# Two-layer hybrid trunk: differential attention, gated linear attention and squared-ReLU MLPs

A Trainium2 kernel in Tile, and a series of changes to it. Each change is traced through the code, then its result is given.

Layer 0 runs eight heads of differential attention over nine query blocks each, with the next head's projection interleaved as a generator. Layer 1 uses four heads of gated linear attention. After each mixer, an output projection and a squared-ReLU MLP follow; the MLP's up and down products use seven block products in place of eight, with every operand split into a high and a low F32R part. SBUF tiles share numbered slots, PSUM is one tile of eight banks chosen by hand, and intermediate results pass through DRAM tiles such as `osp` and `xd`. Semaphores are generated from the order in which the code reads and writes each tile, so that order decides what a read sees.

## The inputs

The reference program's inputs, by name, type and shape:

~~~text
x: float32 [1, 1024, 1024]
meta_tokens: float32 [16, 1024]
mix_norm_w: float32 [2, 1024]
attn_w_in: float32 [1, 1024, 3072]
attn_lambda: float32 [1, 4, 64]
attn_subln_w: float32 [1, 128]
attn_w_out: float32 [1, 1024, 1024]
gla_w_in: float32 [1, 1024, 3088]
gla_w_gate_up: float32 [1, 16, 512]
gla_gate_bias: float32 [1, 512]
gla_norm_w: float32 [1, 256]
gla_w_out: float32 [1, 1024, 1024]
mlp_norm_w: float32 [2, 1024]
mlp_w_up: float32 [2, 1024, 4096]
mlp_w_down: float32 [2, 4096, 1024]
final_norm_w: float32 [1024]
~~~

## The kernel

This version passes the check below. Parts that the changes do not touch are left out, as marked.

~~~python
import math
from contextlib import ExitStack
import concourse.bass as bass
import concourse.tile as tile
from concourse import mybir
from concourse._compat import with_exitstack
F32 = mybir.dt.float32
F32R = mybir.dt.float32r
I32 = mybir.dt.int32
U8 = mybir.dt.uint8
AF = mybir.ActivationFunctionType
ALU = mybir.AluOpType
AX = mybir.AxisListType
P = 128
D = 1024
KT = D // P
NMETA = 16
SEQ = 1024
L = SEQ + NMETA
NH = 8
GH = 4
EPS = 1e-6
LAM0 = 0.2
QUADS = (1, 4, 16)
CH3 = ((0, 348), (348, 346), (694, 346))
CH2 = ((16, 512), (528, 512))
SP_MIXW, SP_MLPW, SP_FINW, SP_SUBW, SP_GB, SP_GNW, SP_N = 0, 16, 32, 40, 41, 45, 47
# ... lines 28 to 33 left out
XB = tuple(range(22, 32)) + tuple(range(34, 40))
HB = (32, 33, 16, 17, 18, 19, 20, 21)
NP = 3
PAIRS = ((0, 3), (1, 4), (2, 5), (6, 7))
KPERM = (0, 1, 2, 6, 3, 4, 5, 7)
CT = ((0, 512), (512, 512))
CTAIL = ((0, 512), (512, 256), (768, 256))
@with_exitstack
def tile_hybrid_trunk(ctx, tc, hT, win, lamp, wout, gwin, gwz, gwup, gwout, wup, wdn, wdl,
# ... lines 43 to 45 left out
    def nm(s):
        uid[0] += 1
        return f"{s}_{uid[0]}"
    cpool = ctx.enter_context(tc.tile_pool(name="cpool", bufs=1))
    spool = ctx.enter_context(tc.tile_pool(name="spool", bufs=1))
    wpool = ctx.enter_context(tc.tile_pool(name="wpool", bufs=2))
    tpool = ctx.enter_context(tc.tile_pool(name="tpool", bufs=4))
    mpool = ctx.enter_context(tc.tile_pool(name="mpool", bufs=2))
    dpool = ctx.enter_context(tc.tile_pool(name="dpool", bufs=1, space=bass.MemoryType.DRAM))
    ppool = ctx.enter_context(tc.tile_pool(name="ppool", bufs=1, space=bass.MemoryType.PSUM))
    def slot(i, name, dt=F32, shape=(P, L)):
        return spool.tile(list(shape), dt, tag=f"s{i}", name=nm(name))
    BANKS = {"pj": 2, "s": 3, "tp": 2, "o": 1}
    PS = ppool.tile([P, 8, 512], F32, name="PS")
    BASE, at = {"pj": 0, "s": 2, "tp": 5, "o": 7}, {}
    def psum(tag):
        i = at.get(tag, 0)
        at[tag] = (i + 1) % BANKS[tag]
        return PS[:, BASE[tag] + i, :]
    cyc = [0]
    ALLB = ["pj", "pj", "s", "s", "s", "tp", "tp", "o"]
    def banks(i, n, w):
        return PS[:, i:i + n, :w]
    def bank_any():
        t = ALLB[cyc[0] % 8]
        cyc[0] += 1
# ... lines 72 to 74 left out
    def tmp(name):
        return tpool.tile([P, 520], F32, tag="tmp", name=nm(name))
    ident = cpool.tile([P, P], F32, name="ident")
    ones = cpool.tile([P, P], F32, name="ones")
    sm = cpool.tile([P, SP_N], F32, name="sm")
    nsd = cpool.tile([P, L], F32, tag="dist", name="nsd")
    one_b = cpool.tile([P, 1], F32, name="one_b")
    nc.scalar.preload_act_table_set("natural_log_exp_and_others")
    nc.vector.memset(one_b, 1.0)
    eps_b = cpool.tile([P, 1], F32, name="eps_b")
# ... lines 85 to 107 left out
    def w_dma(n):
        if n < len(units) and n not in raws:
# ... lines 110 to 114 left out
            raw = wpool.tile([P, KT * P], F32, tag="raw", name=nm("raw"))
# ... lines 116 to 120 left out
    def w_split(n, alloc=None):
# ... lines 122 to 128 left out
        if alloc is None:
            wh = wpool.tile([P, KT * P], F32R, tag="wh", name=nm("wh"))
# ... lines 131 to 138 left out
            wl = wpool.tile([P, KT * P], F32R, tag="wl", name=nm("wl"))
# ... lines 140 to 143 left out
        split[n] = (wh, wl)
    def w_use(ahead=True):
        n = used[0]
        used[0] += 1
# ... lines 148 to 152 left out
        return split[n]
    def mm3(ps, w, wc, xs, c0, n, k0=0, k1=None):
        wh, wl = w
        k1 = len(xs) if k1 is None else k1
# ... lines 157 to 163 left out
    KCOLS = [k * P for k in range(KT)]
    def proj(xs, chunks, evict, bank, done=None, ahead=True, cuts=()):
        w = w_use(ahead)
        for c0, n in chunks:
# ... lines 168 to 177 left out
            yield
    def proj_k(get_x, chunks, evicts, bank, mid=None):
        w = [w_use() for _ in evicts]
        pss = [[bank() for _ in chunks] for _ in evicts]
        for k in range(KT):
            x = get_x(k)
            for u in range(len(evicts)):
                for (c0, n), ps in zip(chunks, pss[u]):
                    for pi, (wi, xi) in enumerate(((0, 0), (1, 0), (0, 1))):
                        nc.tensor.matmul(ps[:, :n], w[u][wi][:, k * P:(k + 1) * P], x[xi][:, c0:c0 + n],
                                         start=k == 0 and pi == 0, stop=k == KT - 1 and pi == 2)
        if mid is not None:
            mid()
        for u, ev in enumerate(evicts):
            for (c0, n), ps in zip(chunks, pss[u]):
                ev(ps, c0, n)
    def split_to(hi, lo, src):
        nc.scalar.copy(hi, src)
        nc.vector.tensor_sub(lo, src, hi.bitcast(F32))
    def drain(g):
        for _ in g:
            pass
    def make_x(h, wcol, sh, sl, s=slice(0, L)):
        xh = slot(sh, "xh", F32R)
        xl = slot(sl, "xl", F32R)
        w = sm[:, wcol:wcol + 1]
        nc.scalar.activation(xh[:, s], h[:, s], AF.Copy, scale=w)
        nc.vector.scalar_tensor_tensor(xl[:, s], h[:, s], w, xh[:, s].bitcast(F32), ALU.mult, ALU.subtract)
        return xh, xl
    def new_acc():
        return cpool.tile([P, L], F32, tag="rs", name=nm("rs"))
    def feed(acc, first, h, chunks):
        for c0, n in chunks:
            if first:
                nc.scalar.activation(acc[:, c0:c0 + n], h[:, c0:c0 + n], AF.Square)
            else:
                q = tmp("sq")
                nc.scalar.activation(q[:, :n], h[:, c0:c0 + n], AF.Square)
                nc.vector.tensor_add(acc[:, c0:c0 + n], acc[:, c0:c0 + n], q[:, :n])
    def finish_rs(acc, chunks, bank, square=False):
        for c0, n in chunks:
            ps = bank()
            nc.tensor.matmul(ps[:, :n], ones, acc[:, c0:c0 + n], start=True, stop=True)
            v = tmp("v")
            r = tmp("r")
            nc.scalar.activation(r[:, :n], ps[:, :n], AF.Ln, bias=eps_b, scale=1.0 / D)
            nc.vector.tensor_scalar(v[:, :n], ps[:, :n], 1.0 / D, EPS, ALU.mult, ALU.add)
            nc.scalar.activation(r[:, :n], r[:, :n], AF.Exp, scale=-0.5)
            nc.vector.tensor_mul(v[:, :n], v[:, :n], r[:, :n])
            nc.vector.scalar_tensor_tensor(v[:, :n], v[:, :n], -0.5, r[:, :n], ALU.mult, ALU.mult)
            nc.vector.scalar_tensor_tensor(acc[:, c0:c0 + n], v[:, :n], 1.5, r[:, :n], ALU.add, ALU.mult)
            if square:
                nc.scalar.activation(acc[:, c0:c0 + n], acc[:, c0:c0 + n], AF.Square)
    def small_rs(ssq, add, cnt, lo, hi):
        w = mpool.tile([P, 16], F32, tag="nrm_w", name=nm("nw"))
        r = mpool.tile([P, 16], F32, tag="nrm_r", name=nm("nr"))
        t = mpool.tile([P, 16], F32, tag="nrm_t", name=nm("nt"))
# ... lines 235 to 249 left out
    for n in range(2):
        raws[n] = wpool.tile([P, KT * P], F32, tag="raw", name=nm("raw"))
        early.append((wpool.tile([P, KT * P], F32R, tag="wh", name=nm("wh")),
                      wpool.tile([P, KT * P], F32R, tag="wl", name=nm("wl"))))
# ... lines 254 to 285 left out
    osp = [dpool.tile([P, 2, L], F32, tag=f"osp{h}", name=f"osp{h}") for h in range(NH)]
    LO, HI = slice(0, 64), slice(64, 128)
    subw = cpool.tile([P, 1], F32, name="subw")
    nlam = cpool.tile([P, 1], F32, name="nlam")
    def ev_scaled(dst, f):
        def ev(ps, c0, n):
            nc.vector.scalar_tensor_tensor(dst[:, c0:c0 + n], ps[:, :n], f, rs[:, c0:c0 + n], ALU.mult, ALU.mult)
        return ev
    def ev_rs(dst):
        def ev(ps, c0, n):
            nc.vector.tensor_mul(dst[:, c0:c0 + n], ps[:, :n], rs[:, c0:c0 + n])
        return ev
    def split_q(h, q):
        b = 16 + 8 * (h % 2)
        Q = [slot(b + c, "Q", F32R) for c in range(2)]
# ... lines 301 to 305 left out
    def split_k(h, k):
        b = 16 + 8 * (h % 2)
        KH = [slot(b + 2 + c, "KH", F32R) for c in range(2)]
        KL = [slot(b + 4 + c, "KL", F32R) for c in range(2)]
# ... lines 310 to 315 left out
    def turn_v(h, v):
        V = slot(16 + 8 * (h % 2) + 6, "V", F32, (P, 8, P))
        Vm = mpool.tile([P, P], F32, tag="vm", name=nm("vm"))
# ... lines 319 to 341 left out
    class Head:
        def __init__(self, h, R):
            self.h, self.R = h, R
            self.sums = mpool.tile([P, 2, 9], F32, tag="sums", name=nm("sums"))
            self.ssq = mpool.tile([P, 9], F32, tag="ssq", name=nm("ssq"))
            self.e, self.pt, self.osb = {}, {}, {}
        def score(self, i):
            if i == 0 and self.h > 0:
                nc.scalar.mul(nsd, nsd, 0.5)
            Q, (KH, KL), sums = self.R["Q"], self.R["K"], self.sums
            nk = NMETA + P * i
            off = 912 if i == 0 else 1024 - P * i
            q0 = 0 if i == 0 else NMETA + P * (i - 1)
            e = [slot(34 + 2 * (i % 3) + c, "e") for c in range(2)]
            st4 = mpool.tile([P, 16], F32, tag="mx", name=nm("mx"))
            mx = st4[:, 0:8].rearrange("p (c j) -> p c j", j=4)
            nmx, rho = st4[:, 8:10], st4[:, 10:12]
            chs = col_chunks(nk)
            for c in range(2):
                for j, (c0, n) in enumerate(chs):
                    ps = psum("s")
                    w = n
                    nc.tensor.matmul(ps[:, :w], Q[c][:, q0:q0 + P], KH[c][:, c0:c0 + w], start=True, stop=False)
                    nc.tensor.matmul(ps[:, :w], Q[c][:, q0:q0 + P], KL[c][:, c0:c0 + w], start=False, stop=True)
                    last = j == len(chs) - 1
                    nc.vector.tensor_tensor_reduce(
                        e[c][:, c0:c0 + n], ps[:, :n], nsd[:, off + c0:off + c0 + n], 1.0,
                        -3.0e38 if j == 0 else mx[:, c, j - 1:j], ALU.add, ALU.max,
                        mx[:, c, 3:4] if last else mx[:, c, j:j + 1])
                nc.vector.tensor_scalar(nmx[:, c:c + 1], mx[:, c, 3:4], -1.0, None, ALU.mult)
                nc.scalar.activation(e[c][:, :nk], e[c][:, :nk], AF.Exp, bias=nmx[:, c:c + 1],
                                     accum_out=sums[:, c, i:i + 1])
                if c == 0:
                    yield
            nc.vector.reciprocal(rho[:, 0:1], sums[:, 1, i:i + 1])
            nc.vector.scalar_tensor_tensor(rho[:, 1:2], sums[:, 0, i:i + 1], nlam, rho[:, 0:1], ALU.mult, ALU.mult)
            nc.vector.scalar_tensor_tensor(e[0][:, :nk], e[1][:, :nk], rho[:, 1:2], e[0][:, :nk],
                                           ALU.mult, ALU.add)
            self.e[i] = e[0]
        def turn(self, i):
            a = self.e.pop(i)
            blocks = [(NMETA + P * b, b) for b in range(i)] + [(0, -1)]
            res = []
            for g in range(0, len(blocks), 4):
                part = blocks[g:g + 4]
                tp = psum("tp")
                pt = tmp("pt")
                w = P * len(part)
                if i == 0:
                    nc.tensor.transpose(tp[:NMETA, :P], a[:, 0:NMETA], ident)
                    nc.scalar.copy(pt[:NMETA, :P], tp[:NMETA, :P])
                else:
                    for j, (c0, b) in enumerate(part):
                        nc.tensor.transpose(tp[:, j * P:(j + 1) * P], a[:, c0:c0 + P], ident)
                    nc.scalar.copy(pt[:, :w], tp[:, :w])
                res += [(pt, j, b) for j, (_, b) in enumerate(part)]
            self.pt[i] = res
        def av(self, i):
            V, Vm = self.R["V"]
            res = self.pt.pop(i)
            o = psum("o")
            n = len(res)
            for d, (pt, j, b) in enumerate(res):
                s = slice(j * P, (j + 1) * P)
                if b < 0:
                    kr = NMETA if i == 0 else P
                    nc.tensor.matmul(o[:, :P], pt[:kr, s], Vm[:kr], start=d == 0, stop=d == n - 1)
                else:
                    nc.tensor.matmul(o[:, :P], pt[:, s], V[:, b, :], start=d == 0, stop=d == n - 1)
            g, lo = (0, 0) if i < 4 else (1, 4)
            if g not in self.osb:
                self.osb[g] = slot((23, 31)[g], "osb", F32, (P, 5, P))
            nc.vector.tensor_copy(self.osb[g][:, i - lo, :], o[:, :P])
            nc.scalar.activation(o[:, :P], o[:, :P], AF.Square, accum_out=self.ssq[:, i:i + 1])
            if i == 3:
                self.norm(0, 4)
            elif i == 8:
                self.norm(4, 9)
# ... lines 420 to 443 left out
    R0 = {}
    def first_ev(ev):
        return lambda ps, c0, n: late.append((ev, ps, c0, n))
    late = []
# ... lines 448 to 466 left out
    lq = mpool.tile([P, 4], F32, tag="lam", name="lq", bufs=1)
# ... lines 468 to 475 left out
    nc.vector.tensor_scalar(subw, sm[:, SP_SUBW:SP_SUBW + 1], 1.0 - LAM0, None, ALU.mult)
    def reload(src, j, base, n=L):
        oh = slot(base[2 * j], "oh", F32R, (P, n))
        ol = slot(base[2 * j + 1], "ol", F32R, (P, n))
# ... lines 480 to 482 left out
    class Cfg:
        def __init__(self, os, hsl, ops, tw):
            self.os, self.hsl, self.ops, self.tw = os, hsl, ops, tw
            self.subs = [(0, 260), (260, 260)] if tw == 520 else [(0, 512)]
# ... lines 487 to 501 left out
    def op_slot(i, name):
        if i == "dist":
            return cpool.tile([P, L], F32R, tag="dist", name=nm(name))
# ... lines 505 to 523 left out
    class OutProj:
        def __init__(self, cfg, osrc, on, hsrc, hm, wcol, kpart):
            self.__dict__.update(locals())
            self.os, self.hs, self.xw, self.X = {}, {}, {}, [None] * 4
# ... lines 528 to 530 left out
        def load_o(self, j):
            self.os[j] = reload(self.osrc[j], j, self.cfg.os, self.on)
# ... lines 533 to 539 left out
        def load_h(self, m):
# ... lines 541 to 543 left out
            self.hs[m] = h
        def run(self, m, w, wc, ks, bank):
            h = self.hs[m]
            if m >= 6:
                self.xw[m] = slot(self.cfg.C[m - 4], "xw")
            for c0, n in self.chunks:
                ps = bank()
                mm3(ps, w, wc, [self.os[k] for k in ks], c0, n)
                nc.vector.tensor_add(h[:, c0:c0 + n], ps[:, :n], h[:, c0:c0 + n])
                if m >= 6:
                    nc.scalar.activation(self.xw[m][:, c0:c0 + n], h[:, c0:c0 + n], AF.Copy, scale=self.wc(m))
                yield
# ... lines 556 to 591 left out
    def up_raw(layer, p):
        cfg = cfgs[layer]
        r = []
        for e in range(2):
            if p % 2 == 0:
                t = wpool.tile([P, KT * P], F32, tag="raw", name=nm("raw"))
            else:
                t = slot(cfg.raw[e], "raw", F32, (P, KT * P))
            nc.sync.dma_start(t, wup[layer, 2 * p + e])
            r.append(t)
        return r
    hm0 = [dpool.tile([P, L], F32, tag=f"hm0{m}", name=f"hm0{m}") for m in range(KT)]
    hm1 = [dpool.tile([P, SEQ], F32, tag=f"hm1{m}", name=f"hm1{m}") for m in range(KT)]
    op0 = OutProj(cfg0, osp, L, [hT[m * P:(m + 1) * P, :] for m in range(KT)], hm0, SP_MLPW, 7)
    def tail0():
        for _ in range(3):
            yield
        for j in range(7):
            op0.load_o(j)
            yield
    R = R0
    prev, turned = [], []
    for h in range(NH):
        hd = Head(h, R)
        R = {}
        fill = att_project(h + 1, R) if h + 1 < NH else tail0()
        for i in range(9):
            prev.append((hd, i))
            sc = hd.score(i)
            for step in "FSFSFAT":
                if step == "T" and len(prev) > 2:
                    turned.append(prev.pop(0))
                    turned[-1][0].turn(turned[-1][1])
                elif step == "S":
                    next(sc, None)
                elif step == "F":
                    next(fill, None)
                elif step == "A" and turned:
                    o, j = turned.pop(0)
                    o.av(j)
    for o, j in turned:
        o.av(j)
    for o, j in prev:
        o.turn(j)
        o.av(j)
    drain(fill)
    drain(op0.partial())
    DORD = (5, 1, 6, 7, 3, 4, 2)
    INTO = {5: (1, 1), 3: (0, 1), 1: (0, 0), 6: (0, 1), 7: (1, 1), 4: (1, 0), 2: (0, 0)}
    WSRC = {5: ("A21", "A22"), 1: ("A11",), 6: (), 7: ("A22",), 3: ("A12",), 4: ("A22",), 2: ("A12",)}
    QUART = ("A11", "A12", "A21", "A22")
    NP2 = 16
    class Down:
        def __init__(self, layer, op, cfg, xd, hook):
# ... lines 646 to 665 left out
            self.xring = list(cfg.os[11:14]) + [cfg.os[15]] + list(cfg.os[7:11]) + list(cfg.os[:7]) + [cfg.os[14]]
        def bank(self, i, mp):
            if self.ns == 2:
                return (0, 4, 2, 6)[mp]
            return ((0, 2, 6, 7), (1, 3, 4, 5))[i in (1, 6, 7, 4)][mp]
# ... lines 671 to 674 left out
        def raw(self, upto, done=None):
            while self.nr < min(upto, len(self.rseq)):
                n = self.nr
                i, h, a = self.rseq[n]
                at = self.raw_place(n)
                if at is None and done is not None and len(self.rawp) >= 2 and self.rawp[-2] >= done:
                    return
                if at is None:
                    self.rawp.append(n)
                    t = wpool.tile([P, KT * P], F32, tag="raw", name=nm("raw"))
                else:
                    t = slot(at, "raw", F32, (P, KT * P))
                if i == 2 and self.ns == 2:
                    nc.sync.dma_start(t, wdl[h])
                else:
                    nc.sync.dma_start(t, wdn[self.layer, QUART.index(a), h])
                self.R[i, h, a] = t
                self.nr += 1
        def raw_of(self, i, j, a):
            return self.R[i, j // 2, a][:, 512 * (j % 2):512 * (j % 2) + 512]
        def w_place(self, n):
# ... lines 696 to 707 left out
        def sum_w(self, upto):
            while self.nsum < min(upto, 80):
                n = self.nsum
                i, j = self.wseq[n]
                if n > self.nw and i in (5, 7, 3) and self.rneed(n) > self.nr:
                    return
                if i in (5, 7, 3):
                    self.raw(self.rneed(n))
                if i == 5:
                    if j % 2 == 0:
                        self.S[j // 2] = slot(self.cfg.ops[j // 2], "S", F32, (P, 2, 512))
                    nc.vector.tensor_add(self.S[j // 2][:, j % 2, :], self.raw_of(5, j, "A21"),
                                         self.raw_of(5, j, "A22"))
                elif i in (7, 3):
                    src = self.raw_of(i, j, WSRC[i][0])
                    nc.vector.tensor_sub(src, src, self.S[j // 2][:, j % 2, :])
                self.nsum += 1
        def make_w(self, upto):
            while self.nw < min(upto, len(self.wseq)):
                n = self.nw
                it = self.wseq[n]
                i = it[0]
                j = it[1] if len(it) == 2 else 4 * it[1] + it[2]
                nr = self.rneed(n)
                self.raw(nr)
                at = self.w_place(n)
                if at is None:
                    self.wp = 1 - self.wp
                    o = wpool.tile([P, KT * P], F32R, tag=("wh", "wl")[self.wp], name=nm("wop"))
                else:
                    o = slot(at, "wop", F32R, (P, KT * P))
                self.sum_w(n + 2)
                if i in (5, 6):
                    src = self.S[j // 2][:, j % 2, :]
                else:
                    src = self.raw_of(i, j, WSRC[i][0])
                split_to(o[:, :512], o[:, 512:], src)
                if i == 1:
                    S = self.S[j // 2][:, j % 2, :]
                    nc.vector.tensor_sub(S, S, src)
                self.W[it] = o
                self.nw += 1
                if j % 2 == 1:
                    self.raw(nr - len(WSRC[i]) + 4, nr - len(WSRC[i]))
        def rneed(self, n):
            i = DORD[n // 16]
            c = sum(8 * len(WSRC[q]) for q in DORD[:n // 16])
            return c + len(WSRC[i]) * ((n % 16) // 2 + 1)
        def dma_x(self, upto):
            while self.nd < min(upto, 112):
                i, kp = self.xseq[self.nd]
                n = self.nd
                if n < 4:
                    at, v = self.cfg.os[14], n % 2
                else:
                    at, v = self.cfg.ops[14 + n // 2 % 2], n % 2
                if at not in self.stage:
                    self.stage[at] = slot(at, "xr", F32, (P, 2, self.tw))
                t = self.stage[at][:, v, :]
                nc.sync.dma_start(t, self.xd[i][kp])
                self.X[i, kp] = t
                self.nd += 1
        def make_x(self, upto):
            tw = self.tw
            while self.nx < min(upto, 112):
                i, kp = self.xseq[self.nx]
                self.dma_x(self.nx + 1)
                o = slot(self.xring[self.nx % 16], "xop", F32R, (P, 2 * tw))
                split_to(o[:, :tw], o[:, tw:], self.X[i, kp])
                self.X[i, kp] = o
                self.nx += 1
                self.dma_x(min(self.nx + 2, 4) if self.nx < 2 else self.nx + 2 if self.nx < 4 else self.nx + 3)
        def lead(self, k):
            if k == 0:
                self.raw(2)
            elif k == 2:
                self.raw(4)
                self.dma_x(2)
            elif k >= 3:
                self.make_w(min(k - 2, 3))
                self.make_x(min(k - 4, 3))
        def mul(self, i, kp, mp, subs, banks, more):
            W = self.W[(i, kp)] if (i, kp) in self.W else self.W[i, mp, kp // 4]
            wc = (mp if (i, kp) in self.W else kp % 4) * P
            X, tw = self.X[i, kp], self.tw
            for q, (wo, xo) in enumerate(((0, 0), (512, 0), (0, tw))):
                for (c0, n), b in zip(subs, banks):
                    nc.tensor.matmul(PS[:, b, :n], W[:, wo + wc:wo + wc + P], X[:, xo + c0:xo + c0 + n],
                                     start=kp == 0 and q == 0 and not more, stop=kp == NP2 - 1 and q == 2,
                                     skip_group_check=more)
        def part(self, e, mp, h, c0=0, n=None):
            c0 += h * self.tw
            return self.acc[4 * (1 - e) + mp][:, c0:c0 + (n or self.tw)]
        def evict(self, i, mp, c0, b, nb, n):
            src = PS[:, b:b + nb, :n]
            if i in self.kept:
                t = tmp("ev")[:, :self.tw]
                nc.scalar.copy(t.rearrange("p (s n) -> p s n", s=nb), src)
                self.adds += [(t, e, mp, h) for e, h in self.kept[i]]
                return
            a = self.part(*(INTO[i][0], mp, INTO[i][1]), c0, nb * n).rearrange("p (s n) -> p s n", s=nb)
            nc.vector.tensor_add(a, src, a)
        def add_kept(self):
            t, e, mp, h = self.adds.pop(0)
            a = self.part(e, mp, h)
            nc.vector.tensor_add(a, a, t)
        def load_acc(self, m, h):
            if m not in self.acc:
                self.acc[m] = slot(self.cfg.acc[m], "hacc")
            nc.sync.dma_start(self.acc[m][:, self.half[h]], self.op.hm[m][:, self.half[h]])
        def run(self):
            ns, subs = self.ns, self.cfg.subs
            t = 0
            for i in DORD[:6]:
                for kp in range(NP2):
                    for mp in range(4):
                        b = self.bank(i, mp)
                        self.mul(i, kp, mp, subs, range(b, b + ns), i in self.more)
                        if kp == NP2 - 1:
                            self.evict(i, mp, 0, b, ns, subs[0][1])
                    if i == 1 and kp < 8:
                        self.load_acc((kp // 2) + 4 * (kp % 2), 1)
                    elif i == 1 and kp < 12:
                        self.load_acc(kp - 4, 0)
                    elif i == 6 and kp < 4:
                        self.load_acc(kp, 0)
                    if self.adds and i in (1, 3) and kp >= (6 if i == 1 else 2):
                        self.add_kept()
                    self.hook(self, i, kp)
                    t += 1
                    self.make_w(t + 6 if t < 72 else t + 4 if t < 92 or ns == 2 else 98 + 2 * (t - 92))
                    self.make_x(min(t + 6 if t < 80 else t + 6 + (t - 79) // 2, self.nx + 2))
            if ns == 2:
                for mp in range(4):
                    for kp in range(NP2):
                        if kp % 4 == 0:
                            self.make_w(96 + 4 * mp + kp // 4 + 4)
                        if mp == 0:
                            self.make_x(96 + kp + 8)
                        b = self.bank(2, mp)
                        self.mul(2, kp, mp, subs, (b, b + 1), False)
                        if kp == NP2 - 1:
                            self.evict(2, mp, 0, b, 2, subs[0][1])
                        self.hook(self, 2, 16 * mp + kp)
            else:
                for s in range(2):
                    sub = [(256 * s, 256)]
                    for j in range(64):
                        kp, mp = (j // 4, j % 4) if s == 0 else (j % 16, j // 16)
                        if s == 0 and mp == 0:
                            self.make_w(96 + kp + 8)
                            self.make_x(96 + kp + 8)
                        b = self.bank((2, 4)[s], mp)
                        self.mul(2, kp, mp, sub, (b,), False)
                        if kp == NP2 - 1:
                            self.evict(2, mp, 256 * s, b, 1, 256)
                        self.hook(self, 2, 64 * s + j)
    PROD = {1: ("A11", "B11"), 2: ("A12", "B21"), 3: ("S4", "B22"), 4: ("A22", "T4"), 5: ("S1", "T1"),
            6: ("S2", "T2"), 7: ("S3", "T3")}
    def up_order(layer):
        if layer == 0:
            lead = [(1, 0), (2, 0), (5, 0)]
            seq = [(6, 0), "rs0", (7, 0), "rs1", (1, 1), "rs2", (4, 0), (2, 1), (3, 0), (6, 1), (5, 1), (7, 1)]
        else:
            lead = [(1, 0), (2, 0), (5, 0), (1, 1), (2, 1), (5, 1)]
            seq = [(6, 0), "rs0", (7, 0), "rs1", (4, 0), (3, 0), (6, 1), (7, 1)]
        for p in range(2, NP2):
            seq += [(1, p), (4, p - 1), (2, p), (3, p - 1), (6, p), (5, p), (7, p)]
        return lead, seq + [(4, NP2 - 1), (3, NP2 - 1)]
    def mlp(layer, op, cfg, hook):
        tw, subs = cfg.tw, cfg.subs
        xd = {i: [dpool.tile([P, tw], F32, tag=f"xd{i}_{p}", name=nm("xd")) for p in range(NP2)] for i in DORD}
        dn = Down(layer, op, cfg, xd, hook)
        ns = len(subs)
        raw, wops, S = {}, {}, {}
        ring = [0]
        first = []
        places = [("w", "wh"), ("w", "wl"), ("w", "wh"), ("w", "wl")] + [("s", i) for i in cfg.wop]
        lead, seq = up_order(layer)
        make = lead + [x for x in seq if not isinstance(x, str)]
        make = [x for x in make if x[1] < 2] + [(i, p) for p in range(2, NP2) for i in (1, 2, 6, 5, 4, 7, 3)]
        made = [0]
        def get_raw(p):
            if p not in raw:
                n = first[0] + p
                raw[p] = raws[n] if n in raws else up_raw(layer, p)
            return raw[p]
        def sums(p, name):
            r0, r1 = get_raw(p)
            a11, a12, a21, a22 = r0[:, :512], r0[:, 512:], r1[:, :512], r1[:, 512:]
            if (p, name) not in S:
                if name == "S1":
                    S[p, name] = a21
                    nc.gpsimd.tensor_add(a21, a21, a22)
                elif name == "S2":
                    S[p, name] = a11
                    nc.gpsimd.tensor_sub(a11, a21, a11)
                elif name == "S3":
                    S[p, name] = a21
                    nc.gpsimd.tensor_sub(a21, a22, a11)
                else:
                    S[p, name] = a12
                    nc.gpsimd.tensor_sub(a12, a12, a11)
            return S[p, name]
        def wop_next():
            if made[0] == len(make):
                return
            i, p = make[made[0]]
            made[0] += 1
            kind, t = places[ring[0] % len(places)]
            ring[0] += 1
            if kind == "w":
                o = wpool.tile([P, KT * P], F32R, tag=t, name=nm("wop"))
            else:
                o = slot(t, "wop", F32R, (P, KT * P))
            r0, r1 = get_raw(p)
            if i == 1:
                sums(p, "S1")
            elif i == 2 and p != 1 and p + 1 < NP2:
                get_raw(p + 1)
            name = PROD[i][0]
            if name[0] == "S":
                src = sums(p, name)
            else:
                src = {"A11": r0[:, :512], "A12": r0[:, 512:], "A22": r1[:, 512:]}[name]
            split_to(o[:, :512], o[:, 512:], src)
            wops[i, p] = o
            if i == 1:
                sums(p, "S2")
            elif i == 5:
                sums(p, "S3")
            elif i == 6:
                sums(p, "S4")
            elif (i, p) == (3, 0):
                get_raw(2)
            elif i == (7 if p > 1 else 4) and 0 < p < NP2 - 1:
                sums(p + 1, "S1")
        def part(ps, o, x, c0, n, kp, start, stop, more):
            xh, xl = x
            for q, (wi, xi) in enumerate(((0, xh), (512, xh), (0, xl))):
                nc.tensor.matmul(ps[:, :n], o[:, wi + kp * P:wi + (kp + 1) * P], xi[:, c0:c0 + n],
                                 start=start and q == 0, stop=stop and q == 2, skip_group_check=more)
        def early():
            first.append(used[0])
            for _ in range(3):
                wop_next()
        op.rest(early)
        X = op.X
# ... lines 956 to 961 left out
        def product(i, p, k0=0, k1=4):
            o, b = wops[i, p], bank_of(i, p)
            for si, (c0, n) in enumerate(subs):
                for kp in range(k0, k1):
                    part(PS[:, b + si, :], o, X[kp][PROD[i][1]], c0, n, kp, kp == 0 and i in (1, 2, 5),
                         kp == 3, i not in (1, 2, 5))
        C = {}
        f, g = slice(0, tw), slice(tw, 2 * tw)
        def flat(ap):
            return ap.rearrange("p (s n) -> p s n", s=ns)
        def gate(p, e, half, src=None):
            c = flat(C[p][e][:, half])
            nc.vector.scalar_tensor_tensor(c, c if src is None else src, 0.0, flat(rs2[:, half]), ALU.max, ALU.mult)
            h = C[p][e][:, half]
            due.append((t + 1, lambda: nc.scalar.activation(h, h, AF.Square)))
        def spill_pair(p):
            C0, C1 = C.pop(p)
            sub = nc.vector.tensor_sub
            T1, T2, T3, T4 = [tmp("T")[:, :tw] for _ in range(4)]
            sub(T1, C0[:, g], C0[:, f])
            nc.sync.dma_start(xd[5][p], T1)
            nc.sync.dma_start(xd[1][p], C0[:, f])
            sub(T3, C1[:, g], C0[:, g])
            nc.sync.dma_start(xd[7][p], T3)
            sub(T2, C1[:, g], T1)
            nc.sync.dma_start(xd[6][p], T2)
            nc.sync.dma_start(xd[3][p], C1[:, g])
# ... lines 989 to 991 left out
        def after(i, p):
            if p not in C:
                C[p] = [slot(cfg.C[2 * (p % 2) + e], "C") for e in range(2)]
            C0, C1 = C[p]
            ps = banks(bank_of(i, p), ns, subs[0][1])
            add = nc.vector.tensor_add
            if i == 1:
                nc.scalar.copy(flat(C0[:, f]), ps)
            elif i == 6:
                nc.scalar.copy(flat(C0[:, g]), ps)
            elif i == 7:
                nc.scalar.copy(flat(C1[:, g]), ps)
                add(flat(C1[:, g]), banks(bank_of(5, p), ns, subs[0][1]), flat(C1[:, g]))
                pend.append((p, 1, g))
            elif i == 2:
                add(flat(C0[:, f]), ps, flat(C0[:, f]))
                pend.append((p, 0, f))
            elif i == 4:
                gate(p, 1, f, ps)
            elif i == 3:
                add(flat(C0[:, g]), ps, flat(C0[:, g]))
                gate(p, 0, g)
            if rs_done[0]:
                while pend:
                    gate(*pend.pop(0))
            if i == 3:
                due.append((t + 2, lambda: spill_pair(p)))
            settle(t)
        due = []
        def settle(now):
            ready = [d for d in due if d[0] <= now]
            due[:] = [d for d in due if d[0] > now]
            for _, d in ready:
                d()
        pend, rs_done = [], [False]
        free = iter((4, 5, 4) if ns == 2 else (6, 7))
        def rs_bank():
            return PS[:, next(free), :]
        for _ in range(len(lead) - 3):
            wop_next()
        for kp in range(4):
            for i, p in lead:
                product(i, p, kp, kp + 1)
        t = 0
        for n, (i, p) in enumerate(lead):
            after(i, p)
            if n < 3:
                wop_next()
        ahead = 7
        t = len(lead)
        for x in seq:
            if isinstance(x, str):
                c0 = 512 * int(x[2])
                finish_rs(rs2, [(c0, min(512, 2 * tw - c0))], rs_bank)
                rs_done[0] = c0 + 512 >= 2 * tw
            else:
                product(*x)
                after(*x)
                t += 1
                for _ in range(2):
                    if made[0] < t + ahead:
                        wop_next()
                if t >= 7 * NP2 - 8:
                    dn.lead(t - 7 * NP2 + 8)
        settle(t + 2)
        used[0] += NP2
        dn.run()
    hsp = [dpool.tile([P, SEQ], F32, tag=f"hsp{m}", name=f"hsp{m}") for m in range(KT)]
    xs0 = {}
    nacc = [None]
    def to_x(dn, m, h):
        s = dn.half[h]
        if m not in xs0:
            xs0[m] = (slot(XB[2 * m], "xh", F32R), slot(XB[2 * m + 1], "xl", F32R))
        if nacc[0] is None:
            nacc[0] = new_acc()
        a, (xh, xl) = dn.acc[m], xs0[m]
        w = sm[:, SP_MIXW + 8 + m:SP_MIXW + 9 + m]
        nc.scalar.activation(xh[:, s], a[:, s], AF.Copy, scale=w)
# ... lines 1071 to 1093 left out
    gsp = [dpool.tile([P, 2, SEQ], F32, tag=f"gsp{m}", name=f"gsp{m}") for m in range(KT)]
    gm = cpool.tile([P, L], F32, tag="dist", name="gla_misc")
    masks = slot(12, "masks", U8, (P, len(QUADS), 192))
    for li in range(len(QUADS)):
        mraw = tpool.tile([P, 192], I32, tag="tmp", name=nm("mraw"))
        nc.sync.dma_start(mraw, masks_d[:, li, :])
        nc.vector.tensor_copy(masks[:, li, :], mraw)
    REAL = slice(NMETA, L)
    gz = slot(0, "gz", F32R)
    nc.gpsimd.memset(gz.bitcast(F32), 0.0)
    ZA, ZB, ZC = slice(0, 16), slice(32, 48), slice(64, 80)
    def gla_gz():
        w, _ = w_use()
        for c0, n in CH3:
            ps = bank_pj()
            for k, (xh, xl) in enumerate(xs):
                nc.tensor.matmul(ps[:, :n], w[:, k * P:(k + 1) * P], xh[:, c0:c0 + n], start=k == 0, stop=False)
                nc.tensor.matmul(ps[:, :n], w[:, k * P:(k + 1) * P], xl[:, c0:c0 + n], start=False, stop=k == KT - 1)
            t = tmp("gzt")
            nc.scalar.copy(t[:16, :n], ps[32:48, :n])
            nc.vector.tensor_add(t[:16, :n], ps[:16, :n], t[:16, :n])
            nc.vector.tensor_mul(t[:16, :n], t[:16, :n], rs[:16, c0:c0 + n])
            gc = gz[:, c0:c0 + n]
            nc.scalar.copy(gc[ZA], t[:16, :n])
            nc.scalar.copy(gc[ZB], t[:16, :n])
            nc.vector.tensor_sub(gc[ZC], t[:16, :n], gc[ZA].bitcast(F32))
            yield
    def gla_qk(hd, R):
        q = slot((1, 7)[hd % 2], "gq")
        if hd == 0:
            proj_k(lambda k: xs[k], CH2, [ev_scaled(q, P ** -0.5)], lambda: psum("tp"),
                   lambda: finish_rs(rs, [(0, 260), (260, 260)], lambda: psum("s")))
            yield
            yield from gla_gz()
        else:
            yield from proj(xs, CH2, ev_scaled(q, P ** -0.5), bank_pj, cuts=(4,))
        wg = mpool.tile([16, P], F32, tag="wg", name=nm("wg"), bufs=1)
        nc.sync.dma_start(wg, gwup[:, hd * P:(hd + 1) * P])
        wz = slot(HB[6], "wz", F32R, (P, P))
        nc.gpsimd.memset(wz.bitcast(F32), 0.0)
        nc.scalar.copy(wz[ZA], wg)
        nc.scalar.copy(wz[ZC], wg)
        nc.vector.tensor_sub(wz[ZB], wg, wz[ZA].bitcast(F32))
        gb = sm[:, SP_GB + hd:SP_GB + hd + 1]
# ... lines 1138 to 1155 left out
    def gla_vg(hd, R):
        V = [slot(3 + e, "gV", F32, (P, 4, 256)) for e in range(2)]
        Vm = mpool.tile([NMETA, 256], F32, tag="vm", name=nm("gvm"))
        G = []
        R.update(V=V, Vm=Vm, G=G)
        def turn(v, e):
            for g in range(2):
                tp = psum("tp")
                for j in range(4):
                    kb = 4 * g + j
                    nc.tensor.transpose(tp[:, j * P:(j + 1) * P],
                                        v[:, NMETA + kb * P:NMETA + (kb + 1) * P], ident)
                nc.scalar.copy(V[g][:, :, e * P:(e + 1) * P], tp.rearrange("p (a b) -> p a b", b=P))
            tp = psum("tp")
            nc.tensor.transpose(tp[:NMETA, :P], v[:, 0:NMETA], ident)
            nc.scalar.copy(Vm[:, e * P:(e + 1) * P], tp[:NMETA, :P])
# ... lines 1172 to 1187 left out
    def gla_scores(hd, R):
        q, k = R["q"], R["k"]
        T = {1: R["T1"]}
        A = slot(HB[4], "A", F32, (P, 8, P))
# ... lines 1192 to 1207 left out
        for li, s in enumerate(QUADS):
            W = 4 * s
# ... lines 1210 to 1280 left out
    def gla_out(hd, R):
        q, V, Vm, G, A, khT, khTm, dec = (R[n] for n in ("q", "V", "Vm", "G", "A", "khT", "khTm", "dec"))
        Sv = gm[:, 0:768].rearrange("p (r e) -> p r e", e=256)
        ssq = mpool.tile([P, 9], F32, tag="ssq", name=nm("gssq"))
# ... lines 1285 to 1340 left out
    R = {}
    drain(gla_qk(0, R))
    for hd in range(GH):
# ... lines 1344 to 1346 left out
        R = R2
    drain(op1.partial())
    fin = [None]
    def sq1(dn, m, c0, n):
        if fin[0] is None:
            fin[0] = cpool.tile([P, L], F32, tag="dist", name="fin_acc")
        feed(fin[0], m == 0, dn.acc[m], [(c0, n)])
    def out1(dn, m, c0, n):
        h = dn.acc[m][:, c0:c0 + n]
        nc.vector.scalar_tensor_tensor(h, h, sm[:, SP_FINW + m:SP_FINW + m + 1], fin[0][:, c0:c0 + n],
                                       ALU.mult, ALU.mult)
        nc.sync.dma_start(out[m * P:(m + 1) * P, c0:c0 + n], h)
    def fin1(c0, n, b):
        finish_rs(fin[0], [(c0, n)], lambda: PS[:, b, :])
    def hook1(dn, i, k):
# ... lines 1362 to 1368 left out
        elif i == 2:
            if k < 32 and k % 8 == 4:
                sq1(dn, k // 8, 0, 512)
            elif 32 <= k < 60 and k % 8 == 2:
                out1(dn, k // 8, 512, 512)
            elif 60 <= k < 64:
                sq1(dn, k - 56, 0, 256)
            elif k == 71:
                fin1(0, 256, 0)
            elif k >= 64 and (k + 1) % 16 == 0:
                sq1(dn, 4 + (k - 64) // 16, 256, 256)
            elif 82 <= k < 114 and k % 4 == 2:
                out1(dn, (k - 82) // 4, 0, 256)
            if k == 127:
                fin1(256, 256, 2)
                for m in range(KT):
                    out1(dn, m, 256, 256)
    mlp(1, op1, cfg1, hook1)
# ... lines 1387 to 1437 left out
def kernel(**inputs):
# ... lines 1439 to 1446 left out
    for name, a in laid.items():
        arrays[f"in_{name}_dram"] = a
        args.append(nc.dram_tensor(f"in_{name}_dram", a.shape, _mybir.dt.from_np(a.dtype), kind="ExternalInput").ap())
    args.append(nc.dram_tensor("out_0_dram", (D, SEQ), _mybir.dt.float32, kind="ExternalOutput").ap())
# ... lines 1451 to 1456 left out
~~~

## The check

Each version is built for the chip and then run in the instruction-level simulator with its race detector on. The run must end, and the outputs must be finite and agree with the reference within bounds. A version can fail by a data race (a PSUM bank conflict among them), a semaphore race, a deadlock, NaN or inf, wrong values, a read of memory that it has not written, or a refusal by the build. The simulator fills memory that was never written with NaN and refuses most reads of bytes that still belong to an earlier tile. Tile gives a tile its slot at its first write; tiles of one tag take their slots in the order in which the code first writes them, while other ready work may be reordered; a deadlock over slots is found when the kernel is built.

## Change 1, to the kernel above

~~~diff
--- before.py
+++ after.py
@@ -604,8 +604,6 @@
     hm1 = [dpool.tile([P, SEQ], F32, tag=f"hm1{m}", name=f"hm1{m}") for m in range(KT)]
     op0 = OutProj(cfg0, osp, L, [hT[m * P:(m + 1) * P, :] for m in range(KT)], hm0, SP_MLPW, 7)
     def tail0():
-        for _ in range(3):
-            yield
         for j in range(7):
             op0.load_o(j)
             yield
~~~

The change removes the three empty yields at the start of `tail0`, so `op0.load_o(j)` is issued earlier while the last head runs. Two things are to be checked: whether every `osp[j]`, up to `osp[6]`, is written by its head's `norm` before `load_o(j)` reads it, and whether the `cfg0.os` slots taken by `reload` are past their earlier tiles' last readers.

`fill` is stepped three times per iteration by "FSFSFAT". Without the empty yields, the n-th `F` of head 7 issues `load_o(n - 1)`, so `load_o(6)` is the seventh `F`, the first step of i = 2. Head 7 starts with (6, 7) and (6, 8) in `prev`. Iteration 0 turns (6, 7), and iteration 1 runs its `av` and turns (6, 8). The `av` of (6, 8) is step `A` of i = 2, five steps after that `F`, and only there does `elif i == 8:` call `self.norm(4, 9)`.

Blocks 4 to 8 of `osp[6]`, 640 of 1040 columns, have no write in front of the load, while `op0` loads all L columns. The later store is ordered behind the read, so the DMA takes DRAM that was never written, and those columns are NaN. `osp[5]` was completed in head 6, so index 6 is the one that breaks.

`reload` takes its pair through `slot`, with one buffer per tag, so a new tile waits for the old tile's accessors. That protects the slots but puts nothing into `osp[6]`.

Verdict: it produces NaN or inf.

Result: the version produced NaN or inf.

~~~text
NonfiniteError: osp6_162 has 81920 nan elements, 61.53846153846154%
~~~

## Change 2, to the kernel above

~~~diff
--- before.py
+++ after.py
@@ -1045,15 +1045,13 @@
                 finish_rs(rs2, [(c0, min(512, 2 * tw - c0))], rs_bank)
                 rs_done[0] = c0 + 512 >= 2 * tw
             else:
+                while made[0] < min(len(make), t + ahead):
+                    wop_next()
                 product(*x)
                 after(*x)
                 t += 1
-                for _ in range(2):
-                    if made[0] < t + ahead:
-                        wop_next()
                 if t >= 7 * NP2 - 8:
                     dn.lead(t - 7 * NP2 + 8)
-        settle(t + 2)
         used[0] += NP2
         dn.run()
     hsp = [dpool.tile([P, SEQ], F32, tag=f"hsp{m}", name=f"hsp{m}") for m in range(KT)]
@@ -1121,8 +1119,8 @@
     def gla_qk(hd, R):
         q = slot((1, 7)[hd % 2], "gq")
         if hd == 0:
-            proj_k(lambda k: xs[k], CH2, [ev_scaled(q, P ** -0.5)], lambda: psum("tp"),
-                   lambda: finish_rs(rs, [(0, 260), (260, 260)], lambda: psum("s")))
+            proj_k(lambda k: xs[k], CH2, [ev_scaled(q, P ** -0.5)], bank_any,
+                   lambda: finish_rs(rs, [(0, 260), (260, 260)], bank_any))
             yield
             yield from gla_gz()
         else:
@@ -1380,7 +1378,7 @@
             elif 82 <= k < 114 and k % 4 == 2:
                 out1(dn, (k - 82) // 4, 0, 256)
             if k == 127:
-                fin1(256, 256, 2)
+                fin1(256, 256, 1)
                 for m in range(KT):
                     out1(dn, m, 256, 256)
     mlp(1, op1, cfg1, hook1)
~~~

The change builds weight operands before each `product`, drops the final `settle(t + 2)`, uses `bank_any` in `gla_qk`, and moves the last `fin1` to bank 1. Two things are to be checked: whether the banks `bank_any` gives `finish_rs` are disjoint from those `proj_k` still holds, and whether every deferred `spill_pair` has run before `dn.run` reads `xd`.

`proj_k` takes one bank for each of the two chunks of `CH2`, and `mid` then lets `finish_rs` take one for (0, 260) and one for (260, 260): four steps of `ALLB` in a row. `ALLB` names `pj` twice, `s` three times, `tp` twice and `o` once, the counts in `BANKS`, and `psum` rotates within a tag. Four neighbouring entries are four banks, so both accumulated chunks are intact when `ev` reads them.

`after` on product 3 files `spill_pair(p)` in `due` for t + 2, and `settle(t)` runs only entries whose time has come. Layer 0 has 3 lead products and 109 in `seq`; the last, (3, 15), runs at t = 111. It files `spill_pair(15)` for 113, then `settle(111)` leaves it in the list. No product follows, and the closing `settle` is gone.

`xd[5][15]` is stored by `spill_pair(15)`, so this tile is never written. `dn.run` begins with product 5 and needs `X[5, 15]` at kp = 15. The `dma_start` in `dma_x` reads the whole unwritten tile, which is NaN throughout.

Verdict: it produces NaN or inf.

Result: the version produced NaN or inf.

~~~text
NonfiniteError: xd_687_5784 has 66560 nan elements, 100%
~~~

## Change 3, to the kernel above

~~~diff
--- before.py
+++ after.py
@@ -604,13 +604,11 @@
     hm1 = [dpool.tile([P, SEQ], F32, tag=f"hm1{m}", name=f"hm1{m}") for m in range(KT)]
     op0 = OutProj(cfg0, osp, L, [hT[m * P:(m + 1) * P, :] for m in range(KT)], hm0, SP_MLPW, 7)
     def tail0():
-        for _ in range(3):
-            yield
         for j in range(7):
             op0.load_o(j)
             yield
     R = R0
-    prev, turned = [], []
+    prev = []
     for h in range(NH):
         hd = Head(h, R)
         R = {}
@@ -618,20 +616,18 @@
         for i in range(9):
             prev.append((hd, i))
             sc = hd.score(i)
-            for step in "FSFSFAT":
+            for step in "FSFSTFA":
                 if step == "T" and len(prev) > 2:
-                    turned.append(prev.pop(0))
-                    turned[-1][0].turn(turned[-1][1])
+                    prev[0][0].turn(prev[0][1])
                 elif step == "S":
                     next(sc, None)
                 elif step == "F":
                     next(fill, None)
-                elif step == "A" and turned:
-                    o, j = turned.pop(0)
+                elif step == "A" and len(prev) > 2:
+                    o, j = prev.pop(0)
                     o.av(j)
-    for o, j in turned:
-        o.av(j)
-    for o, j in prev:
+    while prev:
+        o, j = prev.pop(0)
         o.turn(j)
         o.av(j)
     drain(fill)
@@ -716,11 +712,11 @@
                 if i == 5:
                     if j % 2 == 0:
                         self.S[j // 2] = slot(self.cfg.ops[j // 2], "S", F32, (P, 2, 512))
-                    nc.vector.tensor_add(self.S[j // 2][:, j % 2, :], self.raw_of(5, j, "A21"),
+                    nc.gpsimd.tensor_add(self.S[j // 2][:, j % 2, :], self.raw_of(5, j, "A21"),
                                          self.raw_of(5, j, "A22"))
                 elif i in (7, 3):
                     src = self.raw_of(i, j, WSRC[i][0])
-                    nc.vector.tensor_sub(src, src, self.S[j // 2][:, j % 2, :])
+                    nc.gpsimd.tensor_sub(src, src, self.S[j // 2][:, j % 2, :])
                 self.nsum += 1
         def make_w(self, upto):
             while self.nw < min(upto, len(self.wseq)):
@@ -744,7 +740,7 @@
                 split_to(o[:, :512], o[:, 512:], src)
                 if i == 1:
                     S = self.S[j // 2][:, j % 2, :]
-                    nc.vector.tensor_sub(S, S, src)
+                    nc.gpsimd.tensor_sub(S, S, src)
                 self.W[it] = o
                 self.nw += 1
                 if j % 2 == 1:
@@ -776,7 +772,7 @@
                 split_to(o[:, :tw], o[:, tw:], self.X[i, kp])
                 self.X[i, kp] = o
                 self.nx += 1
-                self.dma_x(min(self.nx + 2, 4) if self.nx < 2 else self.nx + 2 if self.nx < 4 else self.nx + 3)
+                self.dma_x(self.nx + (1 if self.nx < 4 else 2))
         def lead(self, k):
             if k == 0:
                 self.raw(2)
@@ -785,7 +781,7 @@
                 self.dma_x(2)
             elif k >= 3:
                 self.make_w(min(k - 2, 3))
-                self.make_x(min(k - 4, 3))
+                self.make_x(min(k - 2, 4))
         def mul(self, i, kp, mp, subs, banks, more):
             W = self.W[(i, kp)] if (i, kp) in self.W else self.W[i, mp, kp // 4]
             wc = (mp if (i, kp) in self.W else kp % 4) * P
@@ -836,7 +832,7 @@
                     self.hook(self, i, kp)
                     t += 1
                     self.make_w(t + 6 if t < 72 else t + 4 if t < 92 or ns == 2 else 98 + 2 * (t - 92))
-                    self.make_x(min(t + 6 if t < 80 else t + 6 + (t - 79) // 2, self.nx + 2))
+                    self.make_x(t + 6 if t < 80 else t + 6 + (t - 79) // 2)
             if ns == 2:
                 for mp in range(4):
                     for kp in range(NP2):
@@ -1033,12 +1029,13 @@
             for i, p in lead:
                 product(i, p, kp, kp + 1)
         t = 0
-        for n, (i, p) in enumerate(lead):
+        for i, p in lead:
             after(i, p)
-            if n < 3:
-                wop_next()
+            wop_next()
         ahead = 7
         t = len(lead)
+        while made[0] < t + ahead:
+            wop_next()
         for x in seq:
             if isinstance(x, str):
                 c0 = 512 * int(x[2])
@@ -1048,9 +1045,8 @@
                 product(*x)
                 after(*x)
                 t += 1
-                for _ in range(2):
-                    if made[0] < t + ahead:
-                        wop_next()
+                while made[0] < min(len(make), t + ahead):
+                    wop_next()
                 if t >= 7 * NP2 - 8:
                     dn.lead(t - 7 * NP2 + 8)
         settle(t + 2)
@@ -1121,8 +1117,8 @@
     def gla_qk(hd, R):
         q = slot((1, 7)[hd % 2], "gq")
         if hd == 0:
-            proj_k(lambda k: xs[k], CH2, [ev_scaled(q, P ** -0.5)], lambda: psum("tp"),
-                   lambda: finish_rs(rs, [(0, 260), (260, 260)], lambda: psum("s")))
+            proj_k(lambda k: xs[k], CH2, [ev_scaled(q, P ** -0.5)], bank_any,
+                   lambda: finish_rs(rs, [(0, 260), (260, 260)], bank_any))
             yield
             yield from gla_gz()
         else:
~~~

The change reorders the attention steps, removes `tail0`'s delay, moves weight sums to `nc.gpsimd`, and reschedules `make_x`, `dma_x`, `wop_next` and the `gla_qk` banks. Two things are to be checked: whether head 6's last `av` stores `osp[6]` before `load_o(6)` reads it, and whether `make_x` and `dma_x`, including during `lead`, reuse staging and ring slots only after their last readers.

With "FSFSTFA" an iteration turns `prev[0]` and, one `F` later, pops it for `av`. Head 7 begins with (6, 7) and (6, 8) in `prev`, so `av` of (6, 8), which calls `self.norm(4, 9)`, is the last step of i = 1. `load_o(6)` is the seventh `F`, the first step of i = 2. The store is traced first and the load waits for it.

`dma_x` stages n = 0 to 3 in two halves of `os[14]`, and later n in four halves of `ops[14]` and `ops[15]`. After `nx` splits it has reached n = nx while nx < 4, apart from the first two fills, and n = nx + 1 afterwards. The half's former item, n - 2 or n - 4, is already split.

The ring holds 16 operands. In `run`, `make_x` reaches item t + 5, and 109 at t = 96; the items 16 earlier, t - 11 and 93, have had their matmuls traced. Product 2 then keeps items 96 to 111 resident. In `lead` only four ring places are filled, from t = 107, and `ops[14]` is staged from t = 110; `made` already stands at 112, so no up operand queues behind them. Elsewhere `wop_next` keeps the bound t + 7, the sums moved to `nc.gpsimd` touch SBUF tiles alone, and the four `bank_any` calls in `gla_qk` step through four neighbouring entries of `ALLB`, which are four banks.

Verdict: it passes the check.

Result: the version passed the check.

## Change 4, to the kernel above

~~~diff
--- before.py
+++ after.py
@@ -604,13 +604,11 @@
     hm1 = [dpool.tile([P, SEQ], F32, tag=f"hm1{m}", name=f"hm1{m}") for m in range(KT)]
     op0 = OutProj(cfg0, osp, L, [hT[m * P:(m + 1) * P, :] for m in range(KT)], hm0, SP_MLPW, 7)
     def tail0():
-        for _ in range(3):
-            yield
         for j in range(7):
             op0.load_o(j)
             yield
     R = R0
-    prev, turned = [], []
+    prev = []
     for h in range(NH):
         hd = Head(h, R)
         R = {}
@@ -618,20 +616,18 @@
         for i in range(9):
             prev.append((hd, i))
             sc = hd.score(i)
-            for step in "FSFSFAT":
+            for step in "FSFSTFA":
                 if step == "T" and len(prev) > 2:
-                    turned.append(prev.pop(0))
-                    turned[-1][0].turn(turned[-1][1])
+                    prev[0][0].turn(prev[0][1])
                 elif step == "S":
                     next(sc, None)
                 elif step == "F":
                     next(fill, None)
-                elif step == "A" and turned:
-                    o, j = turned.pop(0)
+                elif step == "A" and len(prev) > 2:
+                    o, j = prev.pop(0)
                     o.av(j)
-    for o, j in turned:
-        o.av(j)
-    for o, j in prev:
+    while prev:
+        o, j = prev.pop(0)
         o.turn(j)
         o.av(j)
     drain(fill)
~~~

The change runs `turn` and `av` of a block in the same iteration, drops the `turned` list, and removes `tail0`'s three leading yields. Two things are to be checked: whether head 6's final `av` and `norm` write `osp[6]` before `load_o(6)` reads it, and whether the `pt` and `e` tiles stay valid until their `av` and `turn` have read them.

Head 7 starts with two blocks left in `prev`, (6, 7) and (6, 8). Each iteration appends one block, turns `prev[0]` at `T` and pops it at `A`, so i = 0 finishes (6, 7) and i = 1 finishes (6, 8). That last `av` calls `self.norm(4, 9)` in the final step of i = 1. `tail0` issues one load per `F`, three per iteration, so `load_o(6)` is the first step of i = 2. The store comes first in the code and the load is ordered behind it.

`e` uses slots 34 + 2 * (i % 3) + c, so block n shares slots with block n + 3, across heads too because nine is a multiple of three. Block n is turned two iterations after its score, one iteration before block n + 3 is scored.

`turn` makes at most three `pt` tiles, for the nine key blocks of i = 8, out of four `tmp` buffers. `av` reads them in the same iteration, with one `F` between. An `F` that lacks a buffer waits for `av`, whose inputs belong to a head already projected. `while prev` finishes the last two blocks.

Verdict: it passes the check.

Result: the version passed the check.

## Change 5, on top of change 4

~~~diff
--- before.py
+++ after.py
@@ -916,11 +916,10 @@
                 o = wpool.tile([P, KT * P], F32R, tag=t, name=nm("wop"))
             else:
                 o = slot(t, "wop", F32R, (P, KT * P))
+            if i == 1 and p + 1 < NP2:
+                get_raw(p)
+                get_raw(p + 1)
             r0, r1 = get_raw(p)
-            if i == 1:
-                sums(p, "S1")
-            elif i == 2 and p != 1 and p + 1 < NP2:
-                get_raw(p + 1)
             name = PROD[i][0]
             if name[0] == "S":
                 src = sums(p, name)
@@ -928,16 +927,6 @@
                 src = {"A11": r0[:, :512], "A12": r0[:, 512:], "A22": r1[:, 512:]}[name]
             split_to(o[:, :512], o[:, 512:], src)
             wops[i, p] = o
-            if i == 1:
-                sums(p, "S2")
-            elif i == 5:
-                sums(p, "S3")
-            elif i == 6:
-                sums(p, "S4")
-            elif (i, p) == (3, 0):
-                get_raw(2)
-            elif i == (7 if p > 1 else 4) and 0 < p < NP2 - 1:
-                sums(p + 1, "S1")
         def part(ps, o, x, c0, n, kp, start, stop, more):
             xh, xl = x
             for q, (wi, xi) in enumerate(((0, xh), (512, xh), (0, xl))):
@@ -968,8 +957,7 @@
         def gate(p, e, half, src=None):
             c = flat(C[p][e][:, half])
             nc.vector.scalar_tensor_tensor(c, c if src is None else src, 0.0, flat(rs2[:, half]), ALU.max, ALU.mult)
-            h = C[p][e][:, half]
-            due.append((t + 1, lambda: nc.scalar.activation(h, h, AF.Square)))
+            nc.scalar.activation(C[p][e][:, half], C[p][e][:, half], AF.Square)
         def spill_pair(p):
             C0, C1 = C.pop(p)
             sub = nc.vector.tensor_sub
~~~

The change leaves weight sums to be formed only when `wop_next` needs them, fetches the next raw pair at product 1, and squares immediately in `gate`. Two things are to be checked: whether raw tiles for `p + 1` can take their slots while earlier pairs are still needed, and whether `a21` already holds `S1` whenever `sums` forms `S2`.

`up_raw` puts even pairs in the two `raw` buffers and odd pairs in `cfg.raw`, so pair p + 1 takes the place of pair p - 1. In layer 0, (1, 1) is made before (4, 0) and (3, 0), and now calls `get_raw(2)`. That DMA gets its buffers once those two have read pair 0, and neither needs pair 2, so it waits without a circle. From p = 2 on, every operand of p - 1 is made before (1, p).

`sums` forms S2 with `nc.gpsimd.tensor_sub(a11, a21, a11)`, which needs A21 + A22 in `a21`. In the version it starts from, `sums(p, "S1")` at `i == 1` put it there for pairs 0 and 1, and `sums(p + 1, "S1")`, called at an operand of the pair before, for the later pairs. Now only product 5's operand asks for S1. For pair 0, (5, 0) is made before (6, 0). For pair 1 of layer 0, (6, 1) precedes (5, 1), and for p >= 2 the order is (1, 2, 6, 5, 4, 7, 3).

There `a11` becomes A21 - A11, short by A22. S3 = `a22` - `a11` and S4 = `a12` - `a11` inherit the error. Products 6, 7 and 3 of fifteen pairs in layer 0 multiply finite but wrong weights, and the output is wrong.

Verdict: it gives wrong values.

Result: the version gave wrong values.

~~~text
output 0 (1, 1024, 1024): relative error 9.540e-01 (under 2e-2 is asked for); farthest at (0, 1004, 407): 27.315277099609375 for -19.416152954101562
~~~

## Change 6, to the kernel above

~~~diff
--- before.py
+++ after.py
@@ -895,19 +895,14 @@
         def sums(p, name):
             r0, r1 = get_raw(p)
             a11, a12, a21, a22 = r0[:, :512], r0[:, 512:], r1[:, :512], r1[:, 512:]
-            if (p, name) not in S:
-                if name == "S1":
-                    S[p, name] = a21
-                    nc.gpsimd.tensor_add(a21, a21, a22)
-                elif name == "S2":
-                    S[p, name] = a11
-                    nc.gpsimd.tensor_sub(a11, a21, a11)
-                elif name == "S3":
-                    S[p, name] = a21
-                    nc.gpsimd.tensor_sub(a21, a22, a11)
-                else:
-                    S[p, name] = a12
-                    nc.gpsimd.tensor_sub(a12, a12, a11)
+            if (p, "S1") not in S:
+                S[p, "S1"] = tmp("S1")[:, :512]
+                nc.gpsimd.tensor_add(S[p, "S1"], a21, a22)
+            if name != "S1" and (p, "S2") not in S:
+                S[p, "S3"], S[p, "S2"], S[p, "S4"] = a21, a11, a12
+                nc.gpsimd.tensor_sub(a11, S[p, "S1"], a11)
+                nc.gpsimd.tensor_sub(a21, a22, a11)
+                nc.gpsimd.tensor_sub(a12, a12, a11)
             return S[p, name]
         def wop_next():
             if made[0] == len(make):
@@ -920,11 +915,10 @@
                 o = wpool.tile([P, KT * P], F32R, tag=t, name=nm("wop"))
             else:
                 o = slot(t, "wop", F32R, (P, KT * P))
+            if i == 1 and p + 1 < NP2:
+                get_raw(p)
+                get_raw(p + 1)
             r0, r1 = get_raw(p)
-            if i == 1:
-                sums(p, "S1")
-            elif i == 2 and p != 1 and p + 1 < NP2:
-                get_raw(p + 1)
             name = PROD[i][0]
             if name[0] == "S":
                 src = sums(p, name)
@@ -932,16 +926,6 @@
                 src = {"A11": r0[:, :512], "A12": r0[:, 512:], "A22": r1[:, 512:]}[name]
             split_to(o[:, :512], o[:, 512:], src)
             wops[i, p] = o
-            if i == 1:
-                sums(p, "S2")
-            elif i == 5:
-                sums(p, "S3")
-            elif i == 6:
-                sums(p, "S4")
-            elif (i, p) == (3, 0):
-                get_raw(2)
-            elif i == (7 if p > 1 else 4) and 0 < p < NP2 - 1:
-                sums(p + 1, "S1")
         def part(ps, o, x, c0, n, kp, start, stop, more):
             xh, xl = x
             for q, (wi, xi) in enumerate(((0, xh), (512, xh), (0, xl))):
~~~

The change puts `S1` in a `tmp` tile, forms `S2`, `S3` and `S4` together on first use, and fetches the next raw pair at product 1. Two things are to be checked: whether `S1` can hold its `tmp` slot until product 5's split without blocking `spill_pair` or `finish_rs`, and whether raw quarters are split before being overwritten in place or their slots reassigned.

`tpool` has four `tmp` buffers. For p >= 2, `S1` is written when (6, p) is made and last read by the split of (5, p), the next `wop_next`. `spill_pair` then has three buffers: T1, T3 and T2 take them, and the fourth tile takes T1's or T3's once the readers of that one are done. So the spill completes while `S1` is held, and the split that frees `S1` is never stuck behind it. Layer 1 holds two `S1` tiles before its lead products, but (6, 0) is made in the lead loop and (6, 1) in the pass before "rs0". In layer 0 one is held at "rs1". `finish_rs` needs two buffers and gets them.

`a11`, `a21` and `a12` are overwritten together at (6, p). Every order of `make` has (1, p) and (2, p) earlier, so A11 and A12 are split, and A21 has gone into `S1`. `a22` is never written, which leaves (4, p) its source. `get_raw(p + 1)` at (1, p) reuses pair p - 1's place. For p >= 2 all its operands are made; for p = 1 the DMA waits for pair 0's remaining ones, which need nothing of pair 2.

Verdict: it passes the check.

Result: the version passed the check.

## Change 7, to the kernel above

~~~diff
--- before.py
+++ after.py
@@ -857,10 +857,9 @@
                         if s == 0 and mp == 0:
                             self.make_w(96 + kp + 8)
                             self.make_x(96 + kp + 8)
-                        b = self.bank((2, 4)[s], mp)
-                        self.mul(2, kp, mp, sub, (b,), False)
+                        self.mul(2, kp, mp, sub, (4 * s + mp,), False)
                         if kp == NP2 - 1:
-                            self.evict(2, mp, 256 * s, b, 1, 256)
+                            self.evict(2, mp, 256 * s, 4 * s + mp, 1, 256)
                         self.hook(self, 2, 64 * s + j)
     PROD = {1: ("A11", "B11"), 2: ("A12", "B21"), 3: ("S4", "B22"), 4: ("A22", "T4"), 5: ("S1", "T1"),
             6: ("S2", "T2"), 7: ("S3", "T3")}
@@ -870,7 +869,7 @@
             seq = [(6, 0), "rs0", (7, 0), "rs1", (1, 1), "rs2", (4, 0), (2, 1), (3, 0), (6, 1), (5, 1), (7, 1)]
         else:
             lead = [(1, 0), (2, 0), (5, 0), (1, 1), (2, 1), (5, 1)]
-            seq = [(6, 0), "rs0", (7, 0), "rs1", (4, 0), (3, 0), (6, 1), (7, 1)]
+            seq = [(6, 0), "rs0", (6, 1), "rs1", (7, 0), (7, 1), (4, 0), (3, 0)]
         for p in range(2, NP2):
             seq += [(1, p), (4, p - 1), (2, p), (3, p - 1), (6, p), (5, p), (7, p)]
         return lead, seq + [(4, NP2 - 1), (3, NP2 - 1)]
@@ -885,7 +884,7 @@
         places = [("w", "wh"), ("w", "wl"), ("w", "wh"), ("w", "wl")] + [("s", i) for i in cfg.wop]
         lead, seq = up_order(layer)
         make = lead + [x for x in seq if not isinstance(x, str)]
-        make = [x for x in make if x[1] < 2] + [(i, p) for p in range(2, NP2) for i in (1, 2, 6, 5, 4, 7, 3)]
+        make = [x for x in make if x[1] < 2] + [(i, p) for p in range(2, NP2) for i in (1, 2, 6, 5, 7, 4, 3)]
         made = [0]
         def get_raw(p):
             if p not in raw:
~~~

The change numbers layer 1's last down-product banks `4 * s + mp`, reorders the first up products of layer 1, and makes product 7's operand before product 4's. Two things are to be checked: whether every bank passed to `fin1` is outside those product 2 is accumulating in, and whether the new orders keep each operand, in-place sum and `rs2` ready before its use.

Product 2 of layer 1 accumulates in banks 0 to 3 for s = 0 and in 4 to 7 for s = 1. Products 3 and 4 are evicted before its first matmul, and banks 0 to 3 at k = 60 to 63. `fin1(0, 256, 0)` comes at k = 71, while bank 4 accumulates, and `fin1(256, 256, 2)` at k = 127, after the last `evict`. Both banks are free.

S1 is formed before the split of (1, p), S2 after it, S3 after (5, p) and S4 after (6, p). Every new order keeps 1 and 2 before 6, 5 before 7 and 6 before 3, and `a22` is never overwritten, so 4 may follow 7. Nine operands exist before `seq`, whose first product needs the seventh, and up to two are added per product. "rs1" precedes (7, 0), where the first gates run, so `rs2` is complete for them and for (4, 0) and (3, 0).

(3, 0) at t = 11 files `spill_pair(0)` for 13, after (1, 2) at t = 12 names `C[2]` in the same slots. The first write of `C[2]` waits for that spill, which needs nothing of pair 2, so no circle closes.

Verdict: it passes the check.

Result: the version passed the check.
